# A change to a kernel

A Trainium2 kernel in Tile. Each change is traced through the code before it is run; then its result is given, and at the end why.

## The inputs

From the reference program:

~~~python
D_MODEL = 1024
BATCH = 1
SEQ = 512
DEPTH = 1
GROUP_HEADS = 4
HEAD_DIM = 64
GROUP_WIDTH = GROUP_HEADS * HEAD_DIM
N_GROUPS = 4
D_MIX = N_GROUPS * GROUP_WIDTH
IN_SIZES = (GROUP_WIDTH, GROUP_WIDTH, GROUP_WIDTH, GROUP_WIDTH, GROUP_HEADS, GROUP_HEADS, GROUP_WIDTH, GROUP_WIDTH, GROUP_WIDTH, GROUP_WIDTH, GROUP_WIDTH, GROUP_WIDTH, GROUP_WIDTH, GROUP_WIDTH, GROUP_WIDTH, GROUP_WIDTH)
N_IN = sum(IN_SIZES)
MLSTM_F_OFFSET = 4 * GROUP_WIDTH + GROUP_HEADS
MLSTM_CHUNK = 64
HGRN_CHUNK = 64
SCONV_WIDTH = 3
MOBA_BLOCK = 256
MOBA_TOPK = 3
MOBA_QCHUNK = 32
REL_BUCKETS = 32
REL_MAX_DIST = 128
N_MEM = 256
CROSS_HEADS = 4
CROSS_HEAD_DIM = 128
CROSS_WIDTH = CROSS_HEADS * CROSS_HEAD_DIM
D_FF = 2816
FFN_CONV_WIDTH = 3
RMS_EPS = 1e-6
NEG_BIG = -1e30
DEPTH_2 = 2
A_Q_HEADS = 8
A_KV_HEADS = 2
A_GROUP = A_Q_HEADS // A_KV_HEADS
A_WINDOW = 128
A_BLOCK = 128
B_HEADS = 8
GRID_W = 64
NA_KH = 8
NA_KW = 16
RET_HEADS = 8
RET_DK = D_MODEL // RET_HEADS
RET_CHUNK = 128
def setup_inputs(seed=0):
    out = dict(first_inputs(seed))
    for name, value in second_inputs(seed + 1).items():
        if name != "x":
            out[name + "_2"] = value
    return out
def setup_inputs(seed=0):
    import zlib
    import numpy as np
    out = dict(_drawn_inputs(seed))
    spreads = {}
    factors = {'mlstm_norm': 3.037,
     'hgrn_norm': 2.92,
     'ffn_conv_b': 8.0,
     'attn_norm_e_2': 8.0,
     'q_norm_a_2': 8.0,
     'k_norm_a_2': 8.0,
     'sink_a_2': 6.083,
     'q_norm_b_2': 8.0,
     'k_norm_b_2': 8.0,
     'rpb_b_2': 8.0,
     'ret_norm_o_2': 4.645,
     'ret_gn_o_2': 8.0,
     'mlp_norm_2': 3.254}
    for name, (base, spread) in spreads.items():
        noise = np.random.default_rng([zlib.crc32(name.encode()), seed]).standard_normal(out[name].shape)
        drawn = base * np.exp(spread * noise) if base else spread * noise
        out[name] = jnp.asarray(drawn.astype(out[name].dtype))
    for name, factor in factors.items():
        out[name] = (out[name] * factor).astype(out[name].dtype)
    return out
~~~

## The kernel

This version passes the check below. Parts that the changes do not touch are left out, as marked.

~~~python
import math
import numpy as np
import concourse.bass as bass
import concourse.tile as tile
from concourse import mybir
F32 = mybir.dt.float32
F32R = mybir.dt.float32r
I32 = mybir.dt.int32
AF = mybir.ActivationFunctionType
ALU = mybir.AluOpType
PSUM = bass.MemoryType.PSUM
T = 512
D = 1024
NK = D // 128
RMS_EPS = 1e-6
# ... lines 16 to 21 left out
CAUSAL_Q = [(0, 128), (0, 256), (0, 384), (0, 512)]
BAND_Q = [(0, 256), (0, 384), (128, 384), (256, 256)]
CAUSAL_K = [(0, 512), (128, 384), (256, 256), (384, 128)]
BAND_K = [(0, 256), (0, 384), (128, 384), (256, 256)]
def _offsets(blocks):
    off, n = [], 0
    for _, w in blocks:
        off.append(n)
        n += w
    return off
_IN = {n: 256 * i for i, n in enumerate(["m_q", "m_k", "m_v", "m_o"])}
_IN.update({"gates": 1024})
_IN.update({n: 1032 + 256 * i for i, n in enumerate(
    ["c_b", "c_c", "c_h", "a_q", "a_k", "a_v", "h_q", "h_f", "h_i", "h_g"])})
FM_GROUPS = ["h_f", "h_q", "h_g", "m_q", "m_k", "m_o", "c_b", "c_c", "c_h", "a_q", "a_k"]
# ... lines 37 to 43 stand in the diff
class Vecs:
    LAYOUT = [
        ("norm_mix_pre", 8), ("norm_mix_post", 8), ("mem_norm", 8), ("norm_cross_pre", 8),
        ("norm_cross_post", 8), ("norm_ffn_pre", 8), ("norm_ffn_post", 8), ("attn_norm_e_2", 8),
        ("mlp_norm_0", 8), ("mlp_norm_1", 8), ("ret_norm_o_2", 8), ("b_in", 22),
        ("mlstm_norm", 2), ("hgrn_norm", 2), ("sconv_w", 6), ("ffn_conv_w", 3 * NFF),
        ("ffn_conv_b", NFF), ("q_norm_a_2", 1), ("k_norm_a_2", 1), ("q_norm_b_2", 1),
        ("k_norm_b_2", 1), ("sink_a_2", 8), ("ret_gn_o_2", 16), ("decay_fwd_o_2", 8),
        ("decay_bwd_o_2", 8),
    ]
    START = {}
# ... lines 55 to 58 left out
def _pack_w(w, groups):
    k = w.shape[0] // 128
    out = []
    for cols in groups:
        out.append(w[:, cols].reshape(k, 128, -1).transpose(1, 0, 2).reshape(128, -1))
# ... lines 64 to 72 left out
def _rel_bucket(dist):
# ... lines 74 to 76 left out
    large = exact + (np.log(nf / np.float32(exact)) / np.float32(math.log(REL_MAX_DIST / exact))
                     * np.float32(REL_BUCKETS - exact)).astype(np.int32)
    return np.where(n < exact, n, np.minimum(large, REL_BUCKETS - 1))
def layout(inp):
# ... lines 81 to 124 left out
    col = {}
# ... lines 126 to 128 left out
        col[n] = f[n][0].reshape(-1, 128).T
# ... lines 130 to 134 left out
    for n in ("q_norm_a_2", "k_norm_a_2", "q_norm_b_2", "k_norm_b_2"):
        col[n] = np.tile(f[n][0], 2)[:, None]
    for n in ("sink_a_2", "decay_fwd_o_2", "decay_bwd_o_2"):
        col[n] = np.tile(f[n][0][None], (128, 1))
# ... lines 139 to 159 left out
def constants():
# ... lines 161 to 171 left out
    rel = np.abs(np.arange(384)[None] - 128 - p).astype(np.float32)
# ... lines 173 to 176 left out
class Kernel:
    def __init__(self, tc, A, out, stop=None):
        self.tc, self.nc, self.A, self.out, self.stop = tc, tc.nc, A, out, stop
        self.uid = 0
        self.n_wf, self.n_wh = 4, 6
    def nm(self, s):
        self.uid += 1
        return f"{s}{self.uid}"
    def tl(self, pool, shape, dt, tag, bufs):
        return pool.tile(shape, dt, name=self.nm(tag + "_"), tag=tag, bufs=bufs)
    def s(self):
        return self.tl(self.pa, [128, T], F32, "s", self.n_s)
    def m(self):
        return self.tl(self.pa, [128, T], F32, "m", 14)
    def ps(self, tag="acc", shape=(128, T)):
        return self.tl(self.pp, list(shape), F32, tag, {"acc": 3, "sc": 2, "pt": 2, "o": 1}[tag])
    def vec(self, name, j=0):
        c = Vecs.START[name] + j
        return self.vecs[:, c:c + 1]
    def f(self, r):
        return r.bitcast(F32)
    def mm3(self, ps, lhs, rhs, start, stop):
        (lh, ll), (rh, rl) = lhs, rhs
        mm = self.nc.tensor.matmul
        mm(ps, lhsT=lh, rhs=rh, start=start, stop=False, skip_group_check=True)
        mm(ps, lhsT=lh, rhs=rl, start=False, stop=False, skip_group_check=True)
        self.last_mm = mm(ps, lhsT=ll, rhs=rh, start=False, stop=stop, skip_group_check=True).ins
    def split(self, hi, lo, src, scale=None, bias=None):
        nc = self.nc
        if scale is not None:
            nc.scalar.activation(hi, src, AF.Copy if isinstance(scale, float) else AF.Identity, scale=scale)
            nc.vector.scalar_tensor_tensor(lo, src, scale, self.f(hi), op0=ALU.mult, op1=ALU.subtract)
        elif bias is not None:
            nc.scalar.activation(hi, src, AF.Identity, bias=bias)
            nc.vector.scalar_tensor_tensor(lo, src, bias, self.f(hi), op0=ALU.add, op1=ALU.subtract)
# ... lines 212 to 227 stand in the diff
        kn = kt if kn is None else kn
        per = min(kn, 528 // cols)
        wh, wl = [], []
        for k in range(k0, k0 + kn, per):
            n = min(per, k0 + kn - k) * cols
            wf = self.tl(self.pw, [128, 528], F32, "wf", self.n_wf)
# ... lines 234 to 236 left out
            nc.scalar.copy(h[:, :n], wf[:, :n])
            nc.vector.tensor_tensor(l[:, :n], wf[:, :n], self.f(h[:, :n]), op=ALU.subtract)
            for c in range(0, n, cols):
                wh.append(h[:, c:c + cols])
                wl.append(l[:, c:c + cols])
        return wh, wl
    def gemm(self, name, g, xs, n=T, order=None, tag="acc"):
        xh, xl = xs
        wh, wl = self.weight(name, g, 128, 0, len(xh))
        ps = self.ps(tag)
        order = order or list(range(len(xh)))
        for k in order:
            self.mm3(ps[:, :n], (wh[k], wl[k]), (xh[k][:, :n], xl[k][:, :n]), k == order[0], k == order[-1])
        return ps
    def gemm_lead(self, name, gs, xs, order=None):
        xh, xl = xs
        w = [self.weight(name, g, 128, 0, len(xh)) for g in gs]
        ps = [self.ps() for _ in gs]
        order = order or list(range(len(xh)))
        for k in order:
            for (wh, wl), p in zip(w, ps):
                self.mm3(p, (wh[k], wl[k]), (xh[k], xl[k]), k == order[0], k == order[-1])
        return ps
    def gemm_group(self, name, gs, xs, tags, mid=None):
        xh, xl = xs
        n, nb = len(xh), (len(gs) + 1) // 2
        banks = [self.ps(t) for t in tags]
        halves = [slice(0, 256), slice(256, 512)]
        out = lambda c, u: banks[nb * c + u // 2][:, halves[u % 2]]
# ... lines 266 to 286 left out
    def gemm_tm(self, name, g, cols, xs, evac, ntok=4):
# ... lines 288 to 291 left out
        ps, n = self.ps(), len(xs[0])
# ... lines 293 to 298 left out
    def gemm_tm_as_ready(self, name, g, xs, evac):
        wh, wl = self.weight(name, g, 256)
        ps = [self.ps("sc") for _ in range(2)]
        at = lambda j: ps[j // 2][:, 256 * (j % 2):256 * (j % 2) + 256]
# ... lines 303 to 308 left out
    def sq_acc(self, acc, src, first, eng=None):
# ... lines 310 to 318 left out
    def total(self, acc, n=T, mat=None):
        ps = self.ps("pt")
        self.nc.tensor.matmul(ps[:, :n], lhsT=self.ones if mat is None else mat, rhs=acc[:, :n], start=True, stop=True)
        return ps
# ... lines 323 to 325 left out
        ps = self.ps("pt")
# ... lines 327 to 330 left out
        acc = self.s()
# ... lines 332 to 337 left out
    def rstd_col(self, acc, ntok=4):
        ps = self.ps("pt")
# ... lines 340 to 348 left out
    def gained(self, X, gain, n=T, mul=None):
# ... lines 350 to 361 left out
    def softmax(self, q, k, V, e, qblk, kblk, bias, sink, y, evac):
        nc = self.nc
        qo, ko = _offsets(qblk), _offsets(kblk)
        pr = slice(64 * e, 64 * e + 64)
        P = self.tl(self.pa, [128, 1280], F32, "P", self.n_p)
        st = self.tl(self.pt, [128, 20], F32, "st", 6)
        mx, nm, sm, rs, es = (st[:, 4 * i:4 * i + 4] for i in range(5))
        for i, (c0, w) in enumerate(qblk):
            ps = self.ps("sc")
            qs = slice(128 * i, 128 * i + 128)
            self.mm3(ps[:, :w], (q[0][pr, qs], q[1][pr, qs]),
                     (k[0][pr, c0:c0 + w], k[1][pr, c0:c0 + w]), True, True)
            nc.vector.tensor_tensor_reduce(P[:, qo[i]:qo[i] + w], ps[:, :w], bias(i), 1.0,
                                           -3e38 if sink is None else sink, ALU.add, ALU.max, mx[:, i:i + 1])
        nc.vector.tensor_scalar(nm, mx, -1.0, None, op0=ALU.mult)
        if sink is not None:
            nc.scalar.activation(es, nm, AF.Exp, bias=sink)
        for i, (c0, w) in enumerate(qblk):
            b = P[:, qo[i]:qo[i] + w]
            nc.scalar.activation(b, b, AF.Exp, bias=nm[:, i:i + 1], accum_out=sm[:, i:i + 1])
        yield
        if sink is not None:
            nc.vector.tensor_tensor(sm, sm, es, op=ALU.add)
        nc.vector.reciprocal(rs, sm)
        for i, (c0, w) in enumerate(qblk):
            b = P[:, qo[i]:qo[i] + w]
            nc.vector.tensor_scalar(b, b, rs[:, i:i + 1], None, op0=ALU.mult)
        Ph = self.tl(self.pa, [128, 1280], F32R, "Ph", 2)
        Pl = self.tl(self.pa, [128, 1280], F32R, "Pl", 2)
        for j, (t0, w) in enumerate(kblk):
            pt = self.ps("pt")
            for c in range(0, w, 128):
                i = (t0 + c) // 128
                at = qo[i] + 128 * j - qblk[i][0]
                nc.tensor.transpose(pt[:, c:c + 128], P[:, at:at + 128], self.ident)
            sl = slice(ko[j], ko[j] + w)
            self.split(Ph[:, sl], Pl[:, sl], pt[:, :w])
        yield
        o = self.ps("o")
        first = True
        for j, (t0, w) in sorted(enumerate(kblk), key=lambda z: -z[1][1]):
            sl = slice(ko[j], ko[j] + w)
# ... lines 404 to 409 stand in the diff
        for i in range(2):
            n = nh * 96 if ones else nh * 64
            v = self.tl(self.pa, [128, 4, n], F32R, "v" + str(n), 2 if ones else 4)
            if ones:
                m = self.f(v).rearrange("p j (a c) -> p j a c", c=192)[:, :, :, 64:128]
                self.nc.gpsimd.memset(m, 1.0 - i)
            t.append(v)
        return t
    def vsplit(self, V, j, src):
        nh = src.shape[-1] // 64
        if V[0].shape[-1] == nh * 64:
            self.split(V[0][:, j, :], V[1][:, j, :], src)
        else:
            for a in range(nh // 2):
                s = src[:, 128 * a:128 * a + 128].rearrange("p (h d) -> p h d", d=64)
                h, l = (v[:, j, 192 * a:192 * a + 192].rearrange("p (c d) -> p c d", d=64)[:, 0:3:2, :] for v in V)
                self.nc.scalar.copy(h, s)
                self.nc.vector.tensor_tensor(l, s, self.f(h), op=ALU.subtract)
    @staticmethod
    def vat(V, h):
        return lambda j: tuple(v[:, j, 64 * h:64 * h + 64] for v in V)
    def run(self):
        tc, nc, A = self.tc, self.nc, self.A
        from contextlib import ExitStack
        with ExitStack() as ctx:
            pool = lambda name, **kw: ctx.enter_context(tc.tile_pool(name=name, bufs=1, **kw))
            self.pc, self.pw, self.px, self.pt = pool("consts"), pool("w"), pool("x"), pool("t")
            self.pp = pool("ps", space=PSUM)
            self.X = []
            for k in range(NK):
                x = self.pc.tile([128, T], F32, name=f"X{k}")
                self.X.append(x)
            self.vecs = self.pc.tile([128, Vecs.N], F32, name="vecs")
            nc.scalar.dma_start(self.vecs, A["vecs"])
# ... lines 444 to 446 left out
            cm = self.pc.tile([128, A["c_mats"].shape[1]], F32, name="cm")
            self.load_mats = lambda: nc.sync.dma_start(cm, A["c_mats"])
            m = [cm[:, 128 * i:128 * i + 128] for i in range(cm.shape[1] // 128)]
            self.ident, self.triu, self.levels, self.hsum, self.cross = m[0], m[1], m[2:9], m[9], m[10]
            self.ones = self.pc.tile([128, 128], F32, name="ones")
            nc.vector.memset(self.ones, 1.0)
            self.eps_col = self.pc.tile([128, 2], F32, name="eps")
            nc.vector.memset(self.eps_col[:, 0:1], RMS_EPS)
# ... lines 455 to 464 left out
    def residual(self, m, ps, mul=None):
        nc = self.nc
        if mul is None:
            nc.vector.tensor_tensor(self.X[m], self.X[m], ps, op=ALU.add)
# ... lines 469 to 472 left out
    def out_post(self, name, ys, gain, nxt, first, hold, order=None, by_token=False):
        nc = self.nc
        acc, r = self.s(), self.s()
# ... lines 476 to 478 left out
        def evac(tiles, eng=nc.vector):
            for m, ps, c in tiles:
                self.sq_acc(acc[:, c], ps, m == 0, eng)
            for m, ps, c in tiles:
                nc.scalar.activation(hg[m][:, c], ps, AF.Identity, scale=self.vec(gain, m))
# ... lines 484 to 499 left out
        A, B = halves
        short = len(ys[0]) <= 4
        split = list(range(NK - (5 if short else 3), NK))
        lead = range(3 if len(ys[0]) <= 8 else 0)
        ps = self.gemm_lead(name, lead, ys, order)
# ... lines 505 to 527 left out
        if by_token:
            def finish():
                squares(B, nc.vector)
                return self.rstd_col(acc2)
# ... lines 532 to 559 left out
    def mixer(self):
        nc, A = self.nc, self.A
        with self.tc.tile_pool(name="mix", bufs=1) as pa:
# ... lines 563 to 573 left out
            def half(i, h):
# ... lines 575 to 597 left out
            early = {}
# ... lines 599 to 620 left out
            def qk(group, j, scale=None):
                ps, bias = fm(group, j)
# ... lines 623 to 634 left out
            sc = self.sconv(fm)
            ys = [[None] * NK, [None] * NK]
# ... lines 637 to 641 left out
            KV = []
            run = {"h": hg, "m": ml, "a": mo, "c": sc, "k": self.memory(results, KV)}
# ... lines 644 to 653 left out
    def sigmoid(self, out, z, scale=None):
# ... lines 655 to 659 left out
        nc.scalar.activation(out, out, AF.Exp, scale=-1.0)
        nc.scalar.activation(out, out, AF.Ln, bias=1.0)
# ... lines 662 to 665 left out
    def hgrn(self, fm, xs, brow, early):
        nc, pa = self.nc, self.pa
        V = self.values(4)
        def evac(j, ps):
            t = self.s()
            nc.vector.tensor_tensor(t[:, :256], ps[:, :256], brow, op=ALU.add)
            self.vsplit(V, j, t[:, :256])
        def proj(g, a):
            if (g, a) in early:
                return early[g, a]
            ps, bias = fm(g, a)
# ... lines 677 to 683 left out
        ko = _offsets(CAUSAL_K)
        for a in range(2):
# ... lines 686 to 703 left out
            AT = []
            def prepare(L):
# ... lines 706 to 709 left out
                if L >= 128:
                    for n in range(256 // L):
                        c = (2 * n + 1) * L
                        nc.scalar.activation(ev[:, n, 0, :], kv[:, n, 0, :], AF.Exp, bias=g[:, c - 1:c])
                        nc.scalar.activation(ev[:, n, 1, :], gv[:, n, 1, :], AF.Exp,
                                             bias=ng[:, c // 128 - 1:c // 128])
# ... lines 716 to 727 left out
            for i, L in enumerate(lv):
# ... lines 729 to 734 left out
                if L < 128:
                    pair = [self.ps("sc") for _ in range(2)]
                    for j in range(4):
                        sl = slice(128 * j, 128 * j + 128)
# ... lines 739 to 750 left out
                for e in range(2):
                    pr = slice(64 * e, 64 * e + 64)
                    ps = self.ps("sc")
                    if L == 128:
                        AT.append((self.tl(pa, [128, 1280], F32R, "Ph", 2), self.tl(pa, [128, 1280], F32R, "Pl", 2)))
# ... lines 756 to 758 left out
                    at = 0
                    for j, t0, n in jobs:
                        mm(ps[:, at:at + n], pr, slice(128 * j, 128 * j + 128), slice(t0, t0 + n))
                        at += n
                    at = 0
                    for j, t0, n in jobs:
                        c = ko[j] + t0 - 128 * j
                        self.split(AT[e][0][:, c:c + n], AT[e][1][:, c:c + n], ps[:, at:at + n])
                        at += n
                yield
            for e in range(2):
                for j in range(4):
                    sl = slice(ko[j], ko[j] + 128)
                    self.split(AT[e][0][:, sl], AT[e][1][:, sl], dg[e][:, 128 * j:128 * j + 128])
            hg = proj("h_g", a)
            yield
            silu(hg)
            yield
            o = self.m()
            for e in range(2):
                po = self.ps("o")
                for j, (t0, w) in enumerate(CAUSAL_K):
                    sl = slice(ko[j], ko[j] + w)
                    self.mm3(po[:64, t0:t0 + w], self.vat(V, 2 * a + e)(j), (AT[e][0][:, sl], AT[e][1][:, sl]),
                             j == 0, j == 3)
                nc.scalar.copy(o[64 * e:64 * e + 64], po[:64])
            acc, r = self.s(), self.s()
            nc.scalar.activation(acc, o, AF.Square)
            tot = self.total(acc, mat=self.hsum)
            yield
            self.rsqrt(r, tot, 64, RMS_EPS, tmp=acc)
            nc.vector.tensor_tensor(o, o, r, op=ALU.mult)
            nc.vector.scalar_tensor_tensor(self.X[6 + a], o, self.vec("hgrn_norm", a), hg, op0=ALU.mult, op1=ALU.mult)
            yield
    def mlstm(self, fm, qk, xs, brow):
        nc, pa = self.nc, self.pa
        V = self.values(4, ones=True)
        gates = self.tl(pa, [128, 4, 8], F32, "gates", 1)
        def evac(j, ps):
            t = self.s()
            nc.vector.tensor_tensor(t[:, :264], ps[:, :264], brow, op=ALU.add)
            nc.vector.tensor_copy(gates[:, j, :], t[:, 256:264])
            self.vsplit(V, j, t[:, :256])
        self.gemm_tm("w_in_mv", 0, 264, xs, evac)
        rows = []
        for u in range(2):
            ps = self.ps("pt")
            for j in range(4):
                nc.tensor.transpose(ps[:4, 128 * j:128 * j + 128], gates[:, j, 4 * u:4 * u + 4], self.ident)
            t = self.m()[:4]
            nc.vector.tensor_copy(t, ps[:4, :])
            rows.append(t)
        li, lf = rows
        g, nM, em = (self.m()[:4] for _ in range(3))
        self.logsig(em, lf)
        nc.vector.tensor_tensor_scan(g, em, em, 0.0, op0=ALU.add, op1=ALU.bypass)
# ... lines 815 to 817 left out
        nc.scalar.activation(em, em, AF.Exp, scale=2.0)
        nc.vector.tensor_scalar(nM, nM, -1.0, None, op0=ALU.mult)
        ps = self.ps("pt")
        for j in range(4):
            nc.tensor.transpose(ps[:, 4 * j:4 * j + 4], li[:, 128 * j:128 * j + 128], self.ident[:4, :4])
# ... lines 823 to 825 left out
        ko = _offsets(CAUSAL_K)
        for a in range(2):
# ... lines 828 to 832 left out
            for e in range(2):
                h = 2 * a + e
                pr = slice(64 * e, 64 * e + 64)
                psM = self.ps("pt")
# ... lines 837 to 849 left out
                    ps = self.ps("sc")
# ... lines 851 to 857 left out
                for j, (t0, w) in enumerate(CAUSAL_K):
                    sl = slice(ko[j], ko[j] + w)
# ... lines 860 to 865 left out
            psE = self.ps("pt")
# ... lines 867 to 874 left out
            ps = self.ps("pt")
# ... lines 876 to 881 left out
            pz, bias = fm("m_o", a)
# ... lines 883 to 887 left out
    def sconv(self, fm):
        nc = self.nc
        for a in range(2):
            z = []
            for g in ("c_c", "c_h", "c_b"):
                ps, bias = fm(g, a)
                t = self.s()
                nc.scalar.activation(t, ps, AF.Identity, bias=bias)
                z.append(t)
# ... lines 897 to 901 left out
            self.conv3(c, u, lambda i: self.vec("sconv_w", 2 * i + a))
            nc.vector.tensor_tensor(self.X[2 + a], c, cb, op=ALU.mult)
            yield
    def conv3(self, out, u, w):
        nc = self.nc
        nc.vector.tensor_scalar(out, u, w(2), None, op0=ALU.mult)
        for d in (1, 2):
            nc.vector.scalar_tensor_tensor(out[:, d:], u[:, :T - d], w(2 - d), out[:, d:], op0=ALU.mult, op1=ALU.add)
    def moba(self, qk, xs, brow):
        nc, pa, A = self.nc, self.pa, self.A
        V = self.values(4)
        def evac(j, ps):
            t = self.s()
            nc.vector.tensor_tensor(t[:, :256], ps[:, :256], brow, op=ALU.add)
            self.vsplit(V, j, t[:, :256])
        self.gemm_tm("w_in_av", 0, 256, xs, evac)
        yield
        heads = []
        for a in range(2):
            q = qk("a_q", a, 0.125)
            yield
            k = qk("a_k", a)
            yield
            for e in range(2):
                b = self.m()
                nc.sync.dma_start(b, A["moba_bias"][2 * a + e])
                heads.append(self.softmax(q, k, self.vat(V, 2 * a + e), e, CAUSAL_Q, CAUSAL_K,
                                          lambda i, b=b: b[:, 384 - 128 * i:512], None, self.X[4 + a], nc.scalar.copy))
                next(heads[-1])
                yield
                if len(heads) > 1:
                    next(heads[-2])
                    yield
                    next(heads[-2])
                    yield
        for _ in range(2):
            next(heads[-1])
            yield
    def memory(self, results, out):
        nc, A, pa = self.nc, self.A, self.pa
# ... lines 942 to 944 left out
        for i in range(2):
            t = self.tl(pa, [128, 1280], F32, "P", self.n_p)
            t = t[:, :1024].rearrange("p (k n) -> p k n", n=256)
            nc.sync.dma_start(t, A["memT"][:, 4 * i:4 * i + 4, :])
            M += [t[:, k, :] for k in range(4)]
        yield
        r, acc = self.rstd_of(M, 256, self.m())
        room = [t[:, c:c + 256] for t in [self.xtile() for _ in range(NK)] for c in (0, 256)]
        ms = [room[:NK], room[NK:]]
        for k in range(NK):
            self.split(ms[0][k], ms[1][k], M[k], scale=self.vec("mem_norm", k))
        rc = self.rstd_col(acc, 2)
        yield
        kh, kl = (self.tl(pa, [128, 4, 256], F32R, "v256", 4) for _ in range(2))
        for h in range(4):
# ... lines 960 to 962 left out
            self.split(kh[:, h, :], kl[:, h, :], t[:, :256])
            yield
        vh, vl = (self.tl(pa, [128, 4, 256], F32R, "v256", 4).rearrange("p (j c) d -> p j (c d)", c=2)
                  for _ in range(2))
        out += [(kh, kl), (vh, vl)]
        for c in range(2):
            def evac(j, ps, c=c):
                self.split(vh[:, j, 256 * c:256 * c + 256], vl[:, j, 256 * c:256 * c + 256], ps[:, :256],
                           scale=rc[:, j:j + 1])
            self.gemm_tm("w_cv", c, 256, ms, evac, ntok=2)
            yield
    def cross_attention(self, xs, first, rstd, K, V):
        nc, pa = self.nc, self.pa
        qs, env = [], {}
        ys = [[], []]
# ... lines 978 to 989 left out
        def head(h):
            qh, ql = qs[h]
            P = self.tl(pa, [128, 1280], F32, "P", self.n_p)[:, :1024].rearrange("p (i k) -> p i k", k=256)
            st = self.tl(self.pt, [128, 20], F32, "st", 6)
            mx, nm, sm, rs = (st[:, 4 * i:4 * i + 4] for i in range(4))
            ps = [self.ps("acc" if h % 2 else "sc", (128, 2, 256)) for _ in range(2)]
# ... lines 996 to 1003 left out
            for i in range(4):
                nc.scalar.activation(P[:, i, :], ps[i // 2][:, i % 2, :], AF.Exp, scale=sx[:, i:i + 1],
                                     bias=nm[:, i:i + 1], accum_out=sm[:, i:i + 1])
# ... lines 1007 to 1011 left out
            for j in range(2):
                pt = self.ps("pt")
# ... lines 1014 to 1029 left out
        run = {str(h): head(h) for h in range(4)}
# ... lines 1031 to 1035 left out
    def ffn(self):
        nc = self.nc
        with self.tc.tile_pool(name="ffn", bufs=1) as pa:
            self.pa, self.n_s = pa, 13
            xs, r, first = self.nxt()
            ys, act = [[], []], {}
# ... lines 1042 to 1046 left out
            early, first[3] = scaled(first[3]), None
            def gemm(m):
                return first[m] if m < 4 else [(self.gemm("w_ffn_in", m, xs, tag="sc" if m % 5 > 2 else "acc"), slice(0, T))]
            def gate(pieces, j):
# ... lines 1051 to 1053 left out
                self.conv3(c, g, lambda i: self.vec("ffn_conv_w", NFF * i + j))
                nc.scalar.activation(c, c, AF.Identity, bias=self.vec("ffn_conv_b", j))
                self.softplus(sg, c)
                act[j] = c, sg
            def up(pieces, j):
                c, sg = act[j]
                u = scaled(pieces) if pieces else early
                nc.vector.scalar_tensor_tensor(sg, c, 0.0, sg, op0=ALU.min, op1=ALU.subtract)
                nc.scalar.activation(sg, sg, AF.Exp)
                nc.vector.tensor_tensor(u, u, c, op=ALU.mult)
                nc.vector.tensor_tensor(u, u, sg, op=ALU.mult)
                h = [self.tl(pa, [128, T], F32R, "h", 2 * NFF) for _ in range(2)]
                self.split(*h, u)
                for y, t in zip(ys, h):
                    y.append(t)
            jobs = []
            for j in range(NFF):
                jobs.append((lambda j=j: gemm(2 * j), lambda p, j=j: gate(p, j)))
                jobs.append((lambda j=j: gemm(2 * j + 1), lambda p, j=j: up(p, j)))
            jobs[1:3] = jobs[2:0:-1]
            self.run_ahead(jobs)
            self.nxt = self.out_post("w_ffn_out", ys, "norm_ffn_post", "attn_norm_e_2",
                                     "w_e_a", self.s)
# ... lines 1077 to 1091 stand in the diff
                pieces = gemm(name, m)
                t = pieces[0][0] if m < 3 and name == "w_e_a" else self.s()
                for ps, c in pieces:
                    nc.vector.tensor_tensor(t[:, c], ps, r[:, c], op=ALU.mult)
                q = self.s()
# ... lines 1097 to 1110 stand in the diff
                for ps, c in gemm(name, m):
                    if perm:
                        nc.vector.tensor_tensor(vt.rearrange("p (c r) -> p r c", r=8),
                                                ps.rearrange("p (r c) -> p r c", c=64),
                                                r.rearrange("p (r c) -> p r c", c=64), op=ALU.mult)
                    else:
                        nc.vector.tensor_tensor(vt[:, c], ps, r[:, c], op=ALU.mult)
                yield
                pv = self.ps("pt")
                for j in range(4):
                    nc.tensor.transpose(pv[:, 128 * j:128 * j + 128], vt[:, 128 * j:128 * j + 128], self.ident)
                self.split(V[0].rearrange("p j d -> p (j d)"), V[1].rearrange("p j d -> p (j d)"), pv)
                yield V
            def unperm(y, o):
# ... lines 1125 to 1137 stand in the diff
            def begin():
                for _, gen in jobs:
                    next(gen)
                    yield
            def finish():
# ... lines 1143 to 1165 stand in the diff
                    self.split(yh[k], yl[k], ys[k])
            def out(m, w, ps, ks, start, stop):
# ... lines 1168 to 1189 stand in the diff
    W_AT = {n: i for i, n in enumerate(["S4", "A22", "A11", "A12", "S1", "S3", "S2"])}
    X_AT = ["t4", "B11", "B22", "B21", "t1", "t3", "t2"]
    SEVEN = [("P1", "A11", "B11"), ("P2", "A12", "B21"), ("P3", "S4", "B22"), ("P5", "S1", "t1"),
             ("P7", "S3", "t3"), ("P6", "S2", "t2"), ("P4", "A22", "t4")]
    P_AT = {"P6": (0, 0), "P2": (0, 1), "P5": (1, 0), "P7": (1, 1), "P3": (2, 0), "P4": (2, 1), "P1": (3, 0)}
    def seven_tile(self, dt, tag, bufs):
# ... lines 1196 to 1200 left out
    def both(v):
        return v[:, None, :].to_broadcast([128, 2, 256])
    def seven_x(self, gain, k, room):
        nc, two, both = self.nc, self.two, self.both
        u = self.seven_tile(F32, "F", 3)
        at = lambda i, n=1: u[:, 256 * i:256 * (i + n)]
        nc.scalar.activation(at(0, 2), self.X[k], AF.Identity, scale=self.vec(gain, k))
        nc.scalar.activation(at(2, 2), self.X[k + 1], AF.Identity, scale=self.vec(gain, k + 1))
        if room is None:
# ... lines 1210 to 1212 left out
        else:
            parts = [(1, 2), (3, 1), (4, 2), (6, 1), (0, 1)]
            t = {i: [room() for _ in range(2)] for i in (1, 3, 4, 6)}
            out = lambda i, n: [v[:, :256 * n] if i else v[:, 256:] for v in t[i or 6]]
        got = {}
        def part(i, n):
            h, l = out(i, n)
            self.split(h, l, at(i, n))
            for j in range(n):
                got[self.X_AT[i + j]] = tuple(v[:, 256 * j:256 * j + 256] for v in (h, l))
        nc.vector.tensor_tensor(two(at(4, 2)), two(at(1, 2)), both(at(0)), op=ALU.subtract)
        nc.vector.scalar_tensor_tensor(at(6), at(4), -1.0, at(2), op0=ALU.mult, op1=ALU.subtract)
        nc.vector.scalar_tensor_tensor(at(0), at(6), -1.0, at(3), op0=ALU.mult, op1=ALU.subtract)
# ... lines 1226 to 1228 left out
    def seven_w(self, name, g):
        nc, out = self.nc, []
        for c in range(self.A[name].shape[1]):
            F = self.seven_tile(F32, "F", 3)
            nc.sync.dma_start(F[:, :1024], self.A[name][g, c])
            at = lambda i, n=1: F[:, 256 * i:256 * (i + n)]
# ... lines 1235 to 1237 left out
            h, l = (self.seven_tile(F32R, "W" + t, 2) for t in "hl")
# ... lines 1239 to 1241 left out
    def seven_mm(self, w, ts, tags):
        banks = [self.ps(t) for t in tags]
        P = {n: banks[b][:, 256 * i:256 * i + 256] for n, (b, i) in self.P_AT.items()}
# ... lines 1245 to 1250 left out
    def seven_out(self, banks, Z):
        nc, two, both = self.nc, self.two, self.both
        P1 = self.tl(self.pa, [128, 256], F32, "P1", 1)
        W = self.tl(self.pt, [128, T], F32, "acc2", 1)
# ... lines 1255 to 1260 left out
    def mlp(self, layer, py, jobs):
        nc = self.nc
        with self.tc.tile_pool(name=f"mlp{layer}", bufs=1) as pa:
# ... lines 1264 to 1293 left out
            for q in range(4):
                ys = [[], []]
# ... lines 1296 to 1317 left out
                ps = [self.ps(t) for t in ("sc", "sc", "pt")]
# ... lines 1319 to 1333 left out
    def odd(self, py):
        nc, A = self.nc, self.A
        with self.tc.tile_pool(name="odd", bufs=1) as pa:
# ... lines 1337 to 1345 left out
            c0 = Vecs.START["decay_fwd_o_2"]
            self.logsig(lg, self.vecs[:, c0:c0 + 16])
            kscale = 128.0 ** -0.5
            heads = [{} for _ in range(8)]
            def project():
                for h, env in enumerate(heads):
# ... lines 1352 to 1362 left out
                    def evac(j, ps):
                        t = self.s()[:, :256]
                        st = self.tl(self.pt, [128, 20], F32, "st", 6)
                        nc.scalar.activation(t, ps[:, :256], AF.Copy, scale=rc[:, j:j + 1], accum_out=st[:, 0:1])
                        nc.vector.tensor_scalar(st[:, 1:2], st[:, 0:1], -1.0 / 256, None, op0=ALU.mult)
                        self.split(vh[:, j, :], vl[:, j, :], t, bias=st[:, 1:2])
# ... lines 1369 to 1389 left out
            ys = [[], []]
            def attend():
                for h, env in enumerate(heads):
# ... lines 1393 to 1400 left out
                        ps, ss, t = self.ps("sc"), slice(128 * j, 128 * j + 128), self.s()
# ... lines 1402 to 1406 left out
                    def values(j, a):
                        for i in range(2):
                            dv = slice(128 * i, 128 * i + 128)
                            self.mm3(o[i], (vh[:, j, dv], vl[:, j, dv]), a, j == 0, j == 3)
# ... lines 1411 to 1437 left out
            def result():
                for m in range(NK):
                    ps = product(0, m)
                    if m:
                        self.residual(m - 1, last)
                    last = ps
                    yield
                self.residual(NK - 1, last)
# ... lines 1446 to 1451 left out
def build(tc, A, out, stop=None):
# ... lines 1453 to 1457 left out
    arrays, A = {}, {}
    for name, a in layout(inputs).items():
        arrays[f"in_{name}_dram"] = a
        A[name] = nc.dram_tensor(f"in_{name}_dram", a.shape, mybir.dt.from_np(a.dtype), kind="ExternalInput").ap()
# ... lines 1462 to 1466 left out
~~~

## The check

Each version is built for the chip and then run in the instruction-level simulator with its race detector on. The run must end, and the outputs must be finite and agree with the reference within bounds. A version can fail by a data race, a semaphore race, a deadlock, NaN or inf, wrong values, a read of memory that it has not written, or a refusal by the build. The simulator fills memory that was never written with NaN and refuses most reads of bytes that still belong to an earlier tile. Tile gives a tile its slot at its first write; tiles of one tag take their slots in the order in which the code first writes them, while other ready work may be reordered; a deadlock over slots is found when the kernel is built. The race detector takes semaphore waits and drains, with what follows from them, as order. Queue order serves between TensorE's matmuls and transposes, except in the row-tile case below; on another engine it does not order a compute instruction's write after an earlier compute instruction's read, whatever the distance. It also counts as data races, when nothing orders them, two engines on one PSUM bank and 32-partition quadrant, reads included; two matmuls from different row tiles of one tiling mode into one bank and quadrant; and two Pool instructions in which different Q7 cores both read or both write the same 16 partitions, the cores being counted from each operand's start partition. A wait on an engine's compute instruction covers its earlier compute instructions. Most reads of SBUF or PSUM bytes last written under another tensor's name are refused, padding included.

## Change 1, to the kernel above

~~~diff
--- before.py
+++ after.py
@@ -37,7 +37,9 @@
 FM_TILE = {(g, j): 2 * i + j for i, g in enumerate(FM_GROUPS) for j in range(2)}
 MIX_ORDER = "hhhccahmhhhmhhahhahmhhhhmhmhhmchmmchmcahhmhhhhmhmchhahmmahaamhmaaammmkaaakmmaamkmkkkkakk"
 CROSS_ORDER = "q00q01211023312233"
-EVEN_ORDER = "gggfgggffgAfBgffAgfCABCDgBgADBCDAgffffBCDfBgCggADBAfgfDAfDfCCgBACfDABCBgABfCDADoBCoDCoDo"
+EVEN_ORDER = (
+    "gggfgggffgf" "AgAfgf" "BAgBAfA" "EBgEBfB" "CEgfCEgE" "gfFCgFfCC" "fDFgDFgF" "gffGDGfDD"
+    "offoHGoHGG" "foHoHoH")
 ODD_ORDER = (
     "apggpgppapagagpaaappgpagapapaapaaapaapgapagapaaapaagappgaapaaagpagapagagpagaapaoaaagpaggpagaappa"
     "ogapoaaoapapaaoaapaagaagaaagoaoo")
@@ -212,16 +214,19 @@
         else:
             nc.scalar.copy(hi, src)
             nc.vector.tensor_tensor(lo, src, self.f(hi), op=ALU.subtract)
-    def rsqrt(self, out, v, n, eps, tmp=None):
+    def rsqrt(self, out, v, n, eps, tmp=None, neg=False):
         nc = self.nc
         t = self.s()[:, :out.shape[-1]] if tmp is None else tmp
         t = t[:out.shape[0]]
         bias = {RMS_EPS: self.eps_col[:, 0:1], GN_EPS: self.eps_col[:, 1:2], 0.0: 0.0}[eps]
         nc.scalar.activation(out, v, AF.Ln, scale=1.0 / n, bias=bias)
         nc.scalar.activation(out, out, AF.Exp, scale=-0.5)
-        nc.vector.scalar_tensor_tensor(t, out, -0.5 / n, out, op0=ALU.mult, op1=ALU.mult)
+        if neg:
+            nc.scalar.activation(t, out, AF.Square, scale=math.sqrt(0.5 / n))
+        else:
+            nc.vector.scalar_tensor_tensor(t, out, -0.5 / n, out, op0=ALU.mult, op1=ALU.mult)
         nc.vector.scalar_tensor_tensor(t, v, n * eps, t, op0=ALU.add, op1=ALU.mult)
-        nc.vector.scalar_tensor_tensor(out, t, 1.5, out, op0=ALU.add, op1=ALU.mult)
+        nc.vector.scalar_tensor_tensor(out, t, -1.5 if neg else 1.5, out, op0=ALU.add, op1=ALU.mult)
     def weight(self, name, g, cols, k0=0, kn=None):
         nc, wd = self.nc, self.A[name]
         kt = wd.shape[2] // cols
@@ -404,6 +409,67 @@
             self.mm3(o[:64, t0:t0 + w], V(j), (Ph[:, sl], Pl[:, sl]), first, True)
             first = False
         evac(y[pr], o[:64])
+        yield
+    def softmax_pair(self, q, k, V, qblk, kblk, bias, sink, y, evac):
+        nc = self.nc
+        qo, ko = _offsets(qblk), _offsets(kblk)
+        pr = [slice(0, 64), slice(64, 128)]
+        P = [self.tl(self.pa, [128, 1280], F32, "P", self.n_p) for _ in range(2)]
+        st = [[t[:, 4 * i:4 * i + 4] for i in range(5)] for t in
+              [self.tl(self.pt, [128, 20], F32, "st", 6) for _ in range(2)]]
+        def both(out, lhs, rhs, start):
+            for p, (a, b) in enumerate(((0, 0), (0, 1), (1, 0))):
+                for e in range(2):
+                    nc.tensor.matmul(out[e], lhsT=lhs[e][a], rhs=rhs[e][b], start=start and p == 0, stop=p == 2,
+                                     skip_group_check=True)
+        for half in range(2):
+            for i in (2 * half, 2 * half + 1):
+                c0, w = qblk[i]
+                qs, ks = slice(128 * i, 128 * i + 128), slice(c0, c0 + w)
+                ps = [self.ps("sc") for _ in range(2)]
+                both([p[:, :w] for p in ps], [(q[0][r, qs], q[1][r, qs]) for r in pr],
+                     [(k[0][r, ks], k[1][r, ks]) for r in pr], True)
+                for e in range(2):
+                    s = sink(e)
+                    nc.vector.tensor_tensor_reduce(P[e][:, qo[i]:qo[i] + w], ps[e][:, :w], bias(e, i), 1.0,
+                                                   -3e38 if s is None else s, ALU.add, ALU.max, st[e][0][:, i:i + 1])
+            if half:
+                for e in range(2):
+                    mx, nm, sm, rs, es = st[e]
+                    nc.vector.tensor_scalar(nm, mx, -1.0, None, op0=ALU.mult)
+                    if sink(e) is not None:
+                        nc.scalar.activation(es, nm, AF.Exp, bias=sink(e))
+                    for i, (c0, w) in enumerate(qblk):
+                        b = P[e][:, qo[i]:qo[i] + w]
+                        nc.scalar.activation(b, b, AF.Exp, bias=nm[:, i:i + 1], accum_out=sm[:, i:i + 1])
+            yield
+        W = []
+        for e in range(2):
+            mx, nm, sm, rs, es = st[e]
+            if sink(e) is not None:
+                nc.vector.tensor_tensor(sm, sm, es, op=ALU.add)
+            nc.vector.reciprocal(rs, sm)
+            for i, (c0, w) in enumerate(qblk):
+                b = P[e][:, qo[i]:qo[i] + w]
+                nc.vector.tensor_scalar(b, b, rs[:, i:i + 1], None, op0=ALU.mult)
+            W.append([self.tl(self.pa, [128, 1280], F32R, n, 2) for n in ("Ph", "Pl")])
+            for j, (t0, w) in enumerate(kblk):
+                pt = self.ps("pt")
+                for c in range(0, w, 128):
+                    i = (t0 + c) // 128
+                    at = qo[i] + 128 * j - qblk[i][0]
+                    nc.tensor.transpose(pt[:, c:c + 128], P[e][:, at:at + 128], self.ident)
+                sl = slice(ko[j], ko[j] + w)
+                self.split(W[e][0][:, sl], W[e][1][:, sl], pt[:, :w])
+            yield
+        o = self.ps("o")
+        first = True
+        for j, (t0, w) in sorted(enumerate(kblk), key=lambda z: -z[1][1]):
+            sl = slice(ko[j], ko[j] + w)
+            both([o[r, t0:t0 + w] for r in pr], [V(e, j) for e in range(2)],
+                 [(W[e][0][:, sl], W[e][1][:, sl]) for e in range(2)], first)
+            first = False
+        evac(y, o)
         yield
     def values(self, nh, ones=False):
         t = []
@@ -1077,15 +1143,16 @@
     def even(self):
         nc, A = self.nc, self.A
         with self.tc.tile_pool(name="even", bufs=1) as pa:
-            self.pa, self.n_s = pa, 12
+            self.pa, self.n_s = pa, 9
             xs, r, first = self.nxt()
             rel = pa.tile([128, 384], F32, name="rel")
             nc.scalar.dma_start(rel, A["c_rel"])
-            gq = pa.tile([128, 2], F32, name="gq")
-            for i, n in enumerate(("q_norm_a_2", "q_norm_b_2")):
-                nc.vector.tensor_scalar(gq[:, i:i + 1], self.vec(n), 0.125, None, op0=ALU.mult)
+            gq = pa.tile([128, 4], F32, name="gq")
+            for i, (n, c) in enumerate((("q_norm_a_2", -0.125), ("q_norm_b_2", -0.125), ("k_norm_a_2", -1.0),
+                                        ("k_norm_b_2", -1.0))):
+                nc.vector.tensor_scalar(gq[:, i:i + 1], self.vec(n), c, None, op0=ALU.mult)
             ys = [self.tl(pa, [128, T], F32, "y", 8) for _ in range(8)]
-            self.n_p = 3
+            self.n_p = 4
             def gemm(name, m):
                 return first[m] if name == "w_e_a" and m < 4 else [(self.gemm(name, m, xs), slice(0, T))]
             def qk(name, m, gain, perm=False):
@@ -1097,14 +1164,15 @@
                 nc.scalar.activation(q, t, AF.Square)
                 yield
                 rs = self.s()
-                self.rsqrt(rs, self.total(q, mat=self.hsum), 64, RMS_EPS, tmp=q)
-                nc.vector.scalar_tensor_tensor(q, t, gain, rs, op0=ALU.mult, op1=ALU.mult)
+                self.rsqrt(rs, self.total(q, mat=self.hsum), 64, RMS_EPS, tmp=q, neg=True)
+                if perm:
+                    col = lambda v: v.rearrange("p (r c) -> p r c", c=64)
+                    nc.vector.scalar_tensor_tensor(q.rearrange("p (c r) -> p r c", r=8), col(t), gain, col(rs),
+                                                   op0=ALU.mult, op1=ALU.mult)
+                else:
+                    nc.vector.scalar_tensor_tensor(q, t, gain, rs, op0=ALU.mult, op1=ALU.mult)
                 h, l = (self.tl(pa, [128, T], F32R, "qk", 10) for _ in range(2))
-                if perm:
-                    q = q.rearrange("p (r c) -> p c r", c=64)
-                    self.split(h.rearrange("p (c r) -> p c r", r=8), l.rearrange("p (c r) -> p c r", r=8), q)
-                else:
-                    self.split(h, l, q)
+                self.split(h, l, q)
                 yield h, l
             def value(name, m, perm=False):
                 V, vt = self.values(2), self.s()
@@ -1125,13 +1193,13 @@
                 nc.scalar.copy(y.rearrange("p (r c) -> p c r", c=64), o.rearrange("p (c r) -> p c r", r=8))
             jobs, env = [], {}
             put = lambda key, gen, *args: jobs.append((key, gen(*args)))
-            put("k", qk, "w_e_a", 0, self.vec("k_norm_a_2"))
+            put("k", qk, "w_e_a", 0, gq[:, 2:3])
             put("v", value, "w_e_a", 1)
             put(("q", 0), qk, "w_e_a", 2, gq[:, 0:1])
             put(("q", 1), qk, "w_e_a", 3, gq[:, 0:1])
             for a in range(4):
                 put(("nq", a), qk, "w_e_b", 3 * a, gq[:, 1:2], True)
-                put(("nk", a), qk, "w_e_b", 3 * a + 1, self.vec("k_norm_b_2"), True)
+                put(("nk", a), qk, "w_e_b", 3 * a + 1, gq[:, 3:4], True)
                 put(("nv", a), value, "w_e_b", 3 * a + 2, True)
                 if a < 2:
                     put(("q", a + 2), qk, "w_e_a", a + 4, gq[:, 0:1])
@@ -1143,23 +1211,24 @@
                 for key, gen in jobs:
                     env[key] = next(gen)
                     yield
-            def window(e):
-                for a in range(4):
-                    b = self.tl(pa, [128, 384], F32, "gb", 2)
-                    nc.vector.tensor_scalar(b, rel, -(2.0 ** -(a + 4 * e + 1)), None, op0=ALU.mult)
-                    bias = lambda i: b[:, 128 * (i == 0):128 * (i == 0) + BAND_Q[i][1]]
-                    yield from self.softmax(env["q", a], env["k"], self.vat(env["v"], e), e, BAND_Q, BAND_K, bias,
-                                            self.vec("sink_a_2", a + 4 * e), ys[a], nc.scalar.copy)
-            def neighbours(e):
-                for a in range(4):
-                    b = self.tl(pa, [128, 896], F32, "nb", 2)
-                    nc.sync.dma_start(b, A["na_bias"][2 * a + e])
-                    bias = lambda i: b[:, (0, 256, 256, 640)[i]:(0, 256, 256, 640)[i] + BAND_Q[i][1]]
-                    yield from self.softmax(env["nq", a], env["nk", a], self.vat(env["nv", a], e), e, BAND_Q, BAND_K,
-                                            bias, None, ys[4 + a], unperm)
+            def window(a):
+                b = [self.tl(pa, [128, 384], F32, "gb", 2) for _ in range(2)]
+                for e in range(2):
+                    nc.vector.tensor_scalar(b[e], rel, -(2.0 ** -(a + 4 * e + 1)), None, op0=ALU.mult)
+                bias = lambda e, i: b[e][:, 128 * (i == 0):128 * (i == 0) + BAND_Q[i][1]]
+                yield from self.softmax_pair(env["q", a], env["k"], lambda e, j: self.vat(env["v"], e)(j), BAND_Q, BAND_K,
+                                             bias, lambda e: self.vec("sink_a_2", a + 4 * e), ys[a], nc.scalar.copy)
+            def neighbours(a):
+                b = [self.tl(pa, [128, 896], F32, "nb", 2) for _ in range(2)]
+                for e in range(2):
+                    nc.sync.dma_start(b[e], A["na_bias"][2 * a + e])
+                at = (0, 256, 256, 640)
+                bias = lambda e, i: b[e][:, at[i]:at[i] + BAND_Q[i][1]]
+                yield from self.softmax_pair(env["nq", a], env["nk", a], lambda e, j: self.vat(env["nv", a], e)(j),
+                                             BAND_Q, BAND_K, bias, lambda e: None, ys[4 + a], unperm)
             yh, yl = [None] * NK, [None] * NK
             begun = []
-            early = [0, 4, 1, 5, 2, 6]
+            early = [0, 4, 1, 5, 2, 3, 6]
             def split_y(ks):
                 for k in ks:
                     yh[k], yl[k] = self.xtile(), self.xtile()
@@ -1168,22 +1237,25 @@
                 for k in ks:
                     self.mm3(ps, (w[0][k], w[1][k]), (yh[k], yl[k]), start and k == ks[0], stop and k == ks[-1])
             def result():
-                split_y(early)
-                yield
+                for i in (0, 2, 4):
+                    split_y(early[i:i + 2])
+                    yield
+                split_y(early[6:])
                 for m in range(3):
                     begun.append((self.weight("w_out_e", m, 128), self.ps()))
                     out(m, *begun[m], early, True, False)
                     yield
-            run = {"g": begin(), "f": finish(), "A": window(0), "B": window(1), "C": neighbours(0),
-                   "D": neighbours(1), "o": result()}
+            run = {"g": begin(), "f": finish(), "o": result()}
+            for a in range(4):
+                run["ABCD"[a]], run["EFGH"[a]] = window(a), neighbours(a)
             for c in EVEN_ORDER:
                 next(run[c])
             for gen in run.values():
                 assert next(gen, None) is None
-            split_y([3, 7])
+            split_y([7])
             def rest(m):
                 if m < 3:
-                    out(m, *begun[m], [3, 7], False, True)
+                    out(m, *begun[m], [7], False, True)
                     return begun[m][1]
                 return self.gemm("w_out_e", m, (yh, yl))
             return [(lambda m=m: rest(m), lambda ps, m=m: self.residual(m, ps)) for m in range(NK)]
~~~

### Trace

1. The diff, hunk by hunk.
 - `EVEN_ORDER`: a new string with letters g, f, A to H and o.
 - `rsqrt`: `neg` moves the square to ScalarE and flips the sign of the result.
 - `softmax_pair`: new. It uses tags P (two), st (two), sc (two per block), Ph/Pl, pt and one "o" bank, whose two halves of 64 partitions are both written.
 - `even`: tag "s" goes from 12 to 9 slots, `gq` gets four columns, and `n_p` goes from 3 to 4.
 - `qk`: passes `neg=True`; the permutation moves into the last multiply.
 - `put("k")` and `nk`: negated gains.
 - `window`/`neighbours`: one generator per a, two gb or nb tiles each.
 - `result`: `early` holds seven indices; the tail has only 7.

2. Sign. With `neg`, t = 0.5/n·out². Then t = v·t (plus eps), and out = (t − 1.5)·out = −(1.5 − t)·out. The result is minus the old one. The gains −0.125 and −1.0 cancel it for q and k, for both the a and b norms. `gq[:, 2:3]` and `gq[:, 3:4]` are written by the four-trip loop before use. The values agree.

3. Permutation. Before, q was read as `p (r c) -> p c r` and h written as (c r) with r=8. Now q is written through `p (c r) -> p r c` from t and rs viewed as (r c). Element (r, c) lands at 8c+r, the same place. t and rs are other tiles than q, so nothing overlaps.

4. QK matmuls in `both`. e=0 reads rows 0-63 and e=1 rows 64-127. Two row tiles in one bank and quadrant would be a collision. `ps = [self.ps("sc") for _ in range(2)]` gives them separate banks, which closes it.

5. PV matmuls. Outputs are `o[0:64]` and `o[64:128]`: one bank, different quadrants, contraction over 128 rows. The Trainium skill's PSUM page says that a first matmul clears bits for the bank times the written quadrants, so each half's start leaves the other alone. Sorted order is j=1 (0-384), 2 (128-512), 0, 3. Columns 384-512 meet clear bits at j=2 and overwrite. Numerically sound. The output is a float32r one at start partition 64; the pages say float32r forces col_grp 0xf, but state no refusal. This stays an open minor risk.

6. Generator counts. `softmax_pair` yields five times: two halves, two e, one end. Each of A to H occurs five times. o occurs six times, against 3+3 yields. Jobs: k, v, q0, q1 (1-4), nq0, nk0, nv0, q2 (5-8), nq1, nk1, nv1, q3 (9-12), nq2, nk2, nv2 (13-15), nq3, nk3, nv3 (16-18). g is 18 and f is 18. The asserts hold.

7. Readiness in `env`. A starts at f4 (needs 3); B at f6 (needs 4); E at f7 (needs 6); C at f8; F at f10; D at f12; G at f14; H at f17, its last step after f18. All are met.

8. `result`. `split_y` pairs are [0,4], [1,5], [2,3]. y0 is ready after A5 and y4 after E5, y3 after D5. The first o comes after D5. Index 6 is split at the fourth o, after G5. y7 comes after H5. Fine.

9. Slots of tag "s", now 9. The f step of a qk adds `rs`, and `t` and `q` are both read after `rs` is written: `tmp=q`, then the product of `t`. Early trips: after six g and one f, jobs 2-6 hold 1+2+2+2+2 = 9. f2 frees one, and f3 needs 9. It fits.

10. Middle trip. After `CEgfCEgE` come g13 and f9. Then `gf`: g14 leaves jobs 10-14, which is 2+1+2+2+2 = 9. f10 asks for `rs`, a tenth. Can other work free a slot? Job 11's `vt` is released by f11: transposes into pt, then a split into V. Ahead of it in pt order are only `total` of job 10 and the four pt tiles of C3, which need no "s". The v128 slots of nv0 are free once E5 has run. So reordering may rescue this trip.

11. Late trip. `fDFgDFgF` ends at f12 and g17. Jobs 13-17 hold 2+2+1+2+2 = 9. The next letters are `gffGDGfDD`. g18 wants `vt` for nv3, the tenth, and f13 and f14 want `rs` after it in tag order.

12. What could free a slot here? Jobs 13, 14, 16 and 17 release only after their own `rs`, which comes behind nv3's `vt`. Only nv2's `vt` is left, released by f15's transposes into `pv = self.ps("pt")`. Tag pt has two slots. In code order its next tiles are `total` of f13, `total` of f14, the four of D3, then `pv` of f15. The first two matmuls need only `q` and take both slots. Each is held until `nc.scalar.activation(out, v, AF.Ln, ...)` and the later read of `v`, both of which need `rs`. So D3 and `pv` get no pt slot, `vt` of nv2 stays, `vt` of nv3 never gets one, and neither does `rs`. The cycle closes whatever ready work is moved.

13. Is the count true to the passing code? With the old order the peak is before `ffff`: g12, f7, jobs 8-12 hold 9, plus `rs` is 10, within 12. The method agrees with a version that builds. The returned `r` comes from lines left out; if it also sits in "s" the shortage is only worse.

14. Other tags. P: four slots, two pairs alive at once. In `BAgBAfA` `EBgEBfB`, A ends its transposes before E starts, and C starts after B5. D ends after G starts: two pairs, 4. gb: two slots, A's pair read in its first two steps; B starts after A2. nb likewise. No second fault.

15. Weighing. The slot cycle over "s" and pt follows from printed lines and holds on every schedule, and it would be found when the kernel is built. The column-64 float32r output is only a possible refusal. A deadlock is forecast.

Verdict before the run: it deadlocks (chance of passing: 7 in 100).

### Result

The version deadlocked.

~~~text
DeadlockException: Deadlock detected!
Tile nb_1944_9918 (needed by I-9920, InstDMACopy from kernel.py::1224) is waiting for a slot of tag 'nb' of pool 'even' (bufs=2); all of that tag's slots are held by nb_1900_9725, nb_1901_9726.
Tile acc_2010_10217 (needed by I-10218, InstMatmult from kernel.py::203) is waiting for a slot of tag 'acc' of pool 'ps' (bufs=3); all of that tag's slots are held by acc_1891_9673, acc_1984_10091, acc_1997_10154.
Tile s_1884_9660 (needed by I-9698, InstTensorTensor from kernel.py::1181) is waiting for a slot of tag 's' of pool 'even' (bufs=9); all of that tag's slots are held by s_1779_9143, s_1780_9145, s_1789_9210, s_1790_9212, s_1813_9287, s_1860_9526, s_1861_9528, s_1879_9628, s_1880_9630.
Tile wh_2019_10307 (needed by I-10309, InstTensorCopy from kernel.py::242) is waiting for a slot of tag 'wh' of pool 'w' (bufs=6); all of that tag's slots are held by wh_1979_10081, wh_1982_10087, wh_1992_10144, wh_1995_10150, wh_2005_10207, wh_2008_10213.
Tile pt_1912_9761 (needed by I-9762, InstMatmult from kernel.py::461) is waiting for a slot of tag 'pt' of pool 'ps' (bufs=2); all of that tag's slots are held by pt_1893_9700, pt_1897_9713.
Tile wf_2041_10417 (needed by I-10418, InstDMACopy from kernel.py::239) is waiting for a slot of tag 'wf' of pool 'w' (bufs=4); all of that tag's slots are held by wf_2018_10305, wf_2021_10311, wf_2025_10345, wf_2028_10351.
If the tiles on a line above must be live at the same time, raise bufs= for their tag or give some of them another tag.
  line 1535, in kernel: with tile.TileContext(nc) as tc:
~~~

## Trying a fix

Steps 11 and 12 found it. `s_1884_9660`, the `vt` of nv3, waits behind nine `s` slots of jobs 13 to 17; `pt_1893_9700` and `pt_1897_9713` are the two `total` banks. The repair needs f13 before g17; f10 before g14 mends step 10's tenth tile.

~~~diff
--- before.py
+++ after.py
@@ -39,5 +39,5 @@
 CROSS_ORDER = "q00q01211023312233"
 EVEN_ORDER = (
-    "gggfgggffgf" "AgAfgf" "BAgBAfA" "EBgEBfB" "CEgfCEgE" "gfFCgFfCC" "fDFgDFgF" "gffGDGfDD"
+    "gggfgggffgf" "AgAfgf" "BAgBAfA" "EBgEBfB" "CEgfCEgE" "fgFCgFfCC" "fDFgDFfF" "ggfGDGfDD"
     "offoHGoHGG" "foHoHoH")
 ODD_ORDER = (
~~~

f13 now finds jobs 13 to 16 holding seven and makes eight. g17 and g18 then reach eight, and f14 nine, which fits. f10 also peaks at eight. Letter counts, readiness in `env` and the order of A to H and o stay, and no tile is added. The Ph, v128 and qk slots still free in time. What remains is a fault that the deadlock hid, such as the output at start partition 64 or a race. Chance of passing: 80 in 100.

The patched version was refused by the build.

~~~text
DOES NOT COMPILE: (Matmult: I-8712)Source Kernel "kernel:"File "kernel.py",line 423 [INTERNAL_ERROR] [NCC_IXCG864] ISA check failed
 6# 0x000055676DAA459B in bin/walrus_driver
[cut]
~~~

### A second try, on top of the first

The build now gets past slot allocation, so the deadlock is gone and a refusal that it hid shows. Line 423 lies in `both`, which serves QK and PV. The text, cut at the end, names the matmul I-8712 but no operand. QK is not the likely half: e=1 reads rows 64-127 and writes all 128 partitions, as `softmax` did in the passing version. New is PV: for e=1 a 64-column float32r operand writes `o[64:128]`. The Trainium skill's PSUM page says float32r matmuls force col_grp 0xf, which fits badly with a start at 64; step 5 left this open. Every printed PV that passed writes partitions 0-63, and its evacuation moves them to `y[pr]`. The repair does so for each head. Tag "o" has one bank, so the heads take it in turn; QK stays paired.

~~~diff
--- before.py
+++ after.py
@@ -463,12 +463,12 @@
                 self.split(W[e][0][:, sl], W[e][1][:, sl], pt[:, :w])
             yield
-        o = self.ps("o")
-        first = True
-        for j, (t0, w) in sorted(enumerate(kblk), key=lambda z: -z[1][1]):
-            sl = slice(ko[j], ko[j] + w)
-            both([o[r, t0:t0 + w] for r in pr], [V(e, j) for e in range(2)],
-                 [(W[e][0][:, sl], W[e][1][:, sl]) for e in range(2)], first)
-            first = False
-        evac(y, o)
+        for e in range(2):
+            o = self.ps("o")
+            first = True
+            for j, (t0, w) in sorted(enumerate(kblk), key=lambda z: -z[1][1]):
+                sl = slice(ko[j], ko[j] + w)
+                self.mm3(o[:64, t0:t0 + w], V(e, j), (W[e][0][:, sl], W[e][1][:, sl]), first, True)
+                first = False
+            evac(y[pr[e]], o[:64])
         yield
     def values(self, nh, ones=False):
~~~

Each PV matmul now has the form of `softmax`, which the build accepted, and `unperm` again gets 64 partitions on both sides. The second "o" tile waits only for the first one's copy, which needs nothing later, so no slot cycle arises. Both Ph/Pl pairs live until the fifth step as before. The risk left is that the refused matmul was a QK one after all, or a race or wrong value that the refusal hid. Chance of passing: 87 in 100.

The patched version passed the check.

The run confirms both cures for the check; it was not made on a chip. QK kept `both` and built, so the refused matmul was a PV one; the col_grp reading stays unproven. The two swaps in the order were not tested apart, so the run does not show that moving f10 before g14 was needed. Given up are PV's alternation of heads and the single evacuation. "Every printed PV that passed writes partitions 0-63" is false: `self.mm3(o[i], (vh[:, j, dv], vl[:, j, dv]), a, j == 0, j == 3)` has 128 columns.

## Why change 1 failed

Tile gives a slot at the first write, and tiles of one tag are first written in code order. A slot is therefore no help if its release needs a tile of another tag that queues behind the waiters while they hold all of that tag's slots. Before the change twelve `s` slots stood over a peak of ten.

The refusal has a rule of its own: the back end's ISA check judges each matmul by its operands, whatever its numbers would be. A product that is sound by the bits of its bank and quadrants can still be no legal instruction. The runs put the fault on the 64-column float32r product written at partition 64. Before the change `softmax` wrote it to `o[:64]` and let `evac(y[pr], o[:64])` move it, which protected these lines.

On a chip. The build stops while the instructions are being ordered, so no program exists and nothing reaches a chip.

The trace in hindsight. The forecast was right. Step 12 decided it, with step 11's count. Step 10's guess that the middle shortage could be rescued agrees with the result, since the holders named fit the late trip. Step 13's doubt about `r` is settled: all nine holders fit the job tiles, so `r` is not among them.

Step 5's doubt, a float32r product written at partition 64, was weighed as minor and proved to be a second fault. With the deadlock gone the build refused a matmul in `both`; the patched version, which writes each head's product at partition 0 and leaves QK as it was, passed.

To carry over. When a change cuts a tag's slots and rewrites the order of interleaved generators, count the slots held at each step that takes one, and at a shortage follow the tile that could free one through every other tag it needs, in code order. A doubt about a new operand form stays a fault to reckon with behind the first one: compare it with the forms that the passing code builds.
